# A change to a kernel

A Trainium2 kernel in Tile. Each change is traced through the code before it is run; then its result is given, and at the end why.

## The inputs

From the reference program:

~~~python
D_MODEL = 1024
BATCH = 1
SEQ = 256
DEPTH = 1
CONV_WIDTH = 512
CONV_KERNEL = 31
N_HEADS = 8
QK_NOPE_DIM = 64
QK_ROPE_DIM = 32
V_HEAD_DIM = 64
Q_LORA_RANK = 384
KV_LORA_RANK = 256
ROPE_THETA = 10000.0
Q_BLOCK = 128
QK_HEAD_DIM = QK_NOPE_DIM + QK_ROPE_DIM
MLA_WIDTH = N_HEADS * V_HEAD_DIM
D_FF = 2816
FFN_KERNEL = 3
N_BRANCHES = 2
NORM_EPS = 1e-6
IN_SPLITS = (2 * CONV_WIDTH, Q_LORA_RANK, KV_LORA_RANK, QK_ROPE_DIM, N_BRANCHES * D_MODEL)
D_IN = 2 * CONV_WIDTH + Q_LORA_RANK + KV_LORA_RANK + QK_ROPE_DIM + N_BRANCHES * D_MODEL
DEPTH_2 = 2
N_META = 16
N_MIXERS = 2
SB_HEADS = 16
SB_HEAD_DIM = D_MODEL // SB_HEADS
LRU_WIDTH = D_MODEL
LRU_BLOCKS = 8
LRU_BLOCK_DIM = LRU_WIDTH // LRU_BLOCKS
CONV_WIDTH_2 = 4
LRU_C = 8.0
D_FF_2 = 4 * D_MODEL
EPS = 1e-6
N_SB_LAYERS = (DEPTH_2 + 1) // 2
N_LRU_LAYERS = DEPTH_2 // 2
_drawn_inputs = setup_inputs
def setup_inputs(seed=0):
    out = dict(first_inputs(seed))
    for name, value in second_inputs(seed + 1).items():
        if name != "x":
            out[name + "_2"] = value
    return out
def setup_inputs(seed=0):
    import zlib
    import numpy as np
    out = dict(_drawn_inputs(seed))
    spreads = {}
    factors = {'norm1_g': 5.263,
     'conv_dw_b': 2.981,
     'conv_ln_g': 4.969,
     'conv_ln_b': 5.7,
     'b_conv_out': 3.214,
     'q_norm_g': 8.0,
     'kv_norm_g': 8.0,
     'norm2_g': 3.275,
     'ffn_dw_b': 3.198,
     'norm_mix_2': 3.075,
     'lru_conv_b_2': 24.9,
     'lru_b_rg_2': 124.831,
     'lru_b_ig_2': 29.64,
     'norm_final_2': 23.736,
     'norm_mlp_2': 4.487}
    for name, (base, spread) in spreads.items():
        noise = np.random.default_rng([zlib.crc32(name.encode()), seed]).standard_normal(out[name].shape)
        drawn = base * np.exp(spread * noise) if base else spread * noise
        out[name] = __import__('jax').numpy.asarray(drawn.astype(out[name].dtype))
    for name, factor in factors.items():
        out[name] = (out[name] * factor).astype(out[name].dtype)
    return out
~~~

## The kernel

This version passes the check below. Parts that the changes do not touch are left out, as marked.

~~~python
from collections import deque
from contextlib import ExitStack
import numpy as np
import concourse.bass as bass
import concourse.tile as tile
from concourse import mybir
F32 = mybir.dt.float32
F32R = mybir.dt.float32r
I32 = mybir.dt.int32
AF = mybir.ActivationFunctionType
ALU = mybir.AluOpType
AX = mybir.AxisListType
EVERYWHERE = {AF.Identity, AF.Copy, AF.Square, AF.Abs, AF.Relu}
PSUM = bass.MemoryType.PSUM
P = 128
D = 1024
S = 256
NM = 16
T = S + NM
KD = D // P
EPS = 1e-6
UB = 16
HB = 8
N_RAW = 3
N_SPLIT = 6
LOOK = 4
GELU_AT = 4
Y_AT = {4: (0,), 5: (1, 2), 6: (3, 4, 5), 7: (6, 7)}
REC_GATES = {5: (0, 1, 2), 6: (3, 4), 7: (5, 6)}
NATIVE = {"w_uq", "w_ukv"}
DMA_GATES = (0, 3, 5, 7, 9, 11, 13, 15)
NB = (3, 3, 2, 1, 5, 14)
WARM = 12
SCAN_N = 2
SCAN_AT = {2: (0, 1), 3: (2, 3), 4: (4, 5), 5: (6, 7)}
TAIL = 6
AHEAD = 1
ABREAST = 3
UP_ABREAST = 1
REC_ABREAST = 2
HEADS = 8
FF = 2816
NFF = FF // P
SB_HEADS = 16
NH2 = 4096 // P
MLA_SCALE = 96.0 ** -0.5
NEG = -1e30
VEC = {}
_off = 0
for _n, _c in (("norm1_g", 8), ("conv_dw_w", 4 * 31), ("conv_dw_b", 4), ("conv_ln_g", 4),
               ("conv_ln_b", 4), ("b_conv_out", 8), ("q_norm_g", 3), ("kv_norm_g", 2),
               ("norm2_g", 8), ("ffn_dw_w", 3 * 44), ("ffn_dw_b", 44), ("norm_f_g", 8),
               ("mix0", 8), ("mix1", 8), ("mlp0", 8), ("mlp1", 8), ("lru_conv_w", 32),
               ("lru_conv_b", 8), ("lru_b_rg", 8), ("lru_b_ig", 8), ("lru_lambda", 8),
               ):
    VEC[_n] = (_off, _c)
    _off += _c
NVEC = _off
CST = {}
_off = 0
for _n, _c in (("ident", 128), ("negtri", 128), ("comb", 128), ("mask", 288),
               ("freq", 1), ("phase", 1), ("turn", 1)):
    CST[_n] = (_off, _c)
    _off += _c
NCST = _off
def constants():
    c = np.zeros((P, NCST), np.float32)
    def put(name, a):
        o, n = CST[name]
        c[:, o:o + n] = a
    i = np.arange(P)
    put("ident", np.eye(P))
    put("negtri", -(i[:, None] >= i[None, :]).astype(np.float32))
    comb = np.zeros((P, P), np.float32)
    for r in range(64, 128):
        comb[r, 64 + (r % 32)] = 1.0
        comb[r, 96 + (r % 32)] = 1.0
    put("comb", comb)
    tri = np.where(i[:, None] >= i[None, :], NEG, 0.0)
    mask = np.zeros((P, 288))
    mask[:, 0:16] = tri[:, :16]
    mask[:, 16:144] = tri
    mask[:, 144:272] = tri
    put("mask", mask)
    inv = (1.0 / (np.float32(10000.0) ** (np.arange(0, 32, 2, dtype=np.float32) / np.float32(32)))).astype(np.float32)
    f = np.zeros(P, np.float32)
    ph = np.full(P, np.pi / 2, np.float32)
    for r in range(64, 128):
        f[r] = inv[r % 16]
    ph[96:112] = np.pi
    ph[112:128] = 0.0
    put("freq", f[:, None])
    put("phase", ph[:, None])
    put("turn", ph[:, None] / (2 * np.pi) - 0.01)
    return c
def cut(*sizes):
    edges = np.cumsum((0,) + sizes)
    assert edges[-1] == 8
    return [list(range(a, b)) for a, b in zip(edges, edges[1:])]
GROUPS = {
    "w_mla": cut(4, 1, 1, 1, 1), "w_co": cut(4, 1, 1, 1, 1), "w_out": cut(4, 1, 1, 1, 1),
    "w_down": cut(2, 1, 1, 1, 1, 1, 1), "sb_o": cut(5, 1, 1, 1), "down0": cut(2, 1, 1, 1, 1, 1, 1),
    "lru_out": cut(6, 1, 1),
}
def weight_plan():
    plan = []
    def cols(name, c0, nk):
        for k in range(nk):
            plan.append((name, k, c0))
    def cols_abreast(name, c0s, nk):
        for k in range(nk):
            for c0 in c0s:
                plan.append((name, k, c0))
    def groups(name, nk):
        for ms in GROUPS[name]:
            for k in range(nk):
                for m in ms:
                    plan.append((name, k, m * P))
    cols_abreast("w_a", [10 * P, 6 * P], 8)
    for c in range(1, 4):
        cols("w_a", (6 + 4 + c) * P, 8)
        cols("w_a", (6 + c) * P, 8)
    for m in range(6):
        cols("w_a", m * P, 8)
    for m in range(8):
        cols("w_uq", m * P, 3)
    for m in range(4):
        cols("w_ukv", m * P, 2)
    for k in range(2):
        for m in range(4):
            plan.append(("w_ukv", k, 512 + m * P))
    for m in range(16):
        cols("w_g", (14 + m) * P, 8)
    groups("w_mla", 4)
    groups("w_co", 4)
    groups("w_out", 8)
    cols_abreast("w_up", [(i % 2 * NFF + i // 2) * P for i in range(2 * UP_ABREAST)], 8)
    for j in range(UP_ABREAST, NFF):
        cols("w_up", j * P, 8)
        cols("w_up", FF + j * P, 8)
    groups("w_down", NFF)
    cols_abreast("sb_qkv", [s * D for s in range(3)], 8)
    for p in range(1, 8):
        for s in range(3):
            cols("sb_qkv", s * D + p * P, 8)
    groups("sb_o", 8)
    cols_abreast("up0", [m * P for m in range(ABREAST)], 8)
    for m in range(ABREAST, NH2):
        cols("up0", m * P, 8)
    groups("down0", NH2)
    cols_abreast("lru_in", [D + m * P for m in range(REC_ABREAST)], 8)
    for m in range(REC_ABREAST, 8):
        cols("lru_in", D + m * P, 8)
    for m in range(8):
        cols("lru_in", m * P, 8)
    groups("lru_out", 8)
    cols_abreast("up1", [m * P for m in range(ABREAST)], 8)
    for m in range(ABREAST, NH2):
        cols("up1", m * P, 8)
    for k in range(NH2):
        for m in range(8):
            plan.append(("down1", k, m * P))
    return plan
PLAN = weight_plan()
NBLK = len(PLAN)
NU = (NBLK + UB - 1) // UB
FAST = (2, 3, 5, 7, 8, 10, 12)
DOWN1 = next(i for i, e in enumerate(PLAN) if e[0] == "down1") // HB
def items():
    out = []
    for h in range(NBLK // HB):
        j, odd = divmod(h - DOWN1, 2)
        if h < DOWN1 or j not in FAST:
            out.append(("half", h))
        elif odd:
            out.extend((("m21", h), ("s12", h), ("s34", h)))
        else:
            out.append(("top", h))
    return out
ITEMS = items()
GATE0 = next(i for i, e in enumerate(PLAN) if e[0] == "w_g") // HB
BY_DMA = {GATE0 + m for m in DMA_GATES}
class Stream:
    def __init__(self, nc, w_ap, raw_pool, split_pool):
        self.nc, self.w = nc, w_ap
        self.raw_pool, self.split_pool = raw_pool, split_pool
        self.raw, self.half, self.done = {}, {}, {}
        self.n_dma = self.n_half = self.pos = 0
        self.nhalf = (NBLK + HB - 1) // HB
    def dma(self):
        u = self.n_dma
        if u >= NU:
            return
        t = self.raw_pool.tile([P, UB * P], F32, tag="raw", name=f"raw{u}")
        n = min(UB, NBLK - u * UB) * P
        step = n // 2 if u == 1 else n
        for o in range(0, n, step):
            self.nc.sync.dma_start(out=t[:, o:o + step], in_=self.w[u][:, o:o + step])
        self.raw[u] = t
        self.done[u] = 0
        self.n_dma += 1
    def dma_first(self):
        t = self.raw[0] = self.raw_pool.tile([P, UB * P], F32, tag="raw", name="raw0")
        self.done[0] = 0
        self.n_dma = 1
        for o in range(0, UB * P, 512):
            self.nc.sync.dma_start(out=t[:, o:o + 512], in_=self.w[0][:, o:o + 512])
            yield
    def parts(self, h, src, n, step):
        hi, lo = self.half[h]
        for q in range(0, n, step):
            r = slice(q, q + step)
            self.nc.scalar.copy(out=hi[:, r], in_=src[:, r])
            self.nc.vector.tensor_tensor(out=lo[:, r], in0=src[:, r], in1=hi[:, r].bitcast(F32),
                                         op=ALU.subtract)
    def first_part(self, raw, i):
        hi, lo = self.half[i // 2]
        r = slice(i % 2 * 512, i % 2 * 512 + 512)
        src = raw[:, i * 512:(i + 1) * 512]
        self.nc.scalar.copy(out=hi[:, r], in_=src)
        self.nc.vector.tensor_tensor(out=lo[:, r], in0=src, in1=hi[:, r].bitcast(F32), op=ALU.subtract)
    def native(self, h):
        return PLAN[h * HB][0] in NATIVE
    def source(self, h):
        per = UB // HB
        u = h // per
        while self.n_dma <= u:
            self.dma()
        o = (h % per) * HB * P
        return self.raw[u][:, o:o + HB * P]
    def sums(self, h):
        (m11, m12), (m21, m22) = ((x[:, 0:512], x[:, 512:1024]) for x in (self.source(h - 1), self.source(h)))
        t = self.sum_tile()
        for i, (x, y) in enumerate(((m21, m22), (m12, m22), (t[:, 0:512], m12), (t[:, 1024:1536], m11))):
            self.nc.vector.tensor_tensor(out=t[:, i * 512:(i + 1) * 512], in0=x, in1=y, op=ALU.add)
        return t
    def split(self):
# ... lines 238 to 247 left out
        else:
            hi = self.split_pool.tile([P, HB * P], F32R, tag="wh", name=f"wh{i}")
            lo = self.split_pool.tile([P, HB * P], F32R, tag="wl", name=f"wl{i}")
# ... lines 251 to 272 left out
    def refill(self):
        per = UB // HB
        while self.raw:
            u = min(self.raw)
            if self.done[u] < min(per, self.nhalf - u * per):
                break
            del self.raw[u]
            self.dma()
    def ahead(self, look=LOOK):
        self.refill()
        while self.n_half < self.pos // HB + look:
            if not self.split():
                break
    def take(self, key, n=1):
# ... lines 287 to 301 left out
def build(tc, wall, x_t, meta_t, pos, vec, cst, gw, g_fin, out):
    nc = tc.nc
    ctx = ExitStack()
    with ctx:
        ctx.enter_context(tc.manual_schedule(engines={mybir.EngineType.PE, mybir.EngineType.SP}))
        enter = ctx.enter_context
        raw_pool = enter(tc.tile_pool(name="raw", bufs=N_RAW))
        split_pool = enter(tc.tile_pool(name="split", bufs=N_SPLIT))
        one = enter(tc.tile_pool(name="one", bufs=1))
        row = enter(tc.tile_pool(name="row", bufs=1))
        tmp = enter(tc.tile_pool(name="tmp", bufs=2))
        ps = enter(tc.tile_pool(name="ps", bufs=1, space=PSUM))
        bg = deque()
        def psum(tag, bufs):
            return ps.tile([P, 512], F32, tag="ps", bufs=8, name="ps_" + tag)
        def mm_tile():
            return psum("mm", 3)
        def t272(tag, bufs=2, dt=F32):
            return tmp.tile([P, T], dt, tag=tag, bufs=bufs, name=tag)
        vec_t = one.tile([P, NVEC], F32, name="vec_t")
        cst_t = one.tile([P, NCST], F32, name="cst_t")
        xres = one.tile([P, KD, T], F32, name="xres")
        w = Stream(nc, wall, raw_pool, split_pool)
        def v(name, i=0, n=1):
            o, _ = VEC[name]
            return vec_t[:, o + i:o + i + n]
        def c(name):
            o, n = CST[name]
            return cst_t[:, o:o + n]
        ident = c("ident")
        ones = one.tile([P, P], F32, name="ones")
        ident_r = one.tile([P, P], F32R, name="ident_r")
        nones_r = one.tile([P, P], F32R, name="nones_r")
        ntri_r = one.tile([P, P], F32R, name="ntri_r")
        mask_r = one.tile([P, 288], F32R, name="mask_r")
        def tables(name):
            i = nc.scalar.preload_act_table_set(name)
            tc.stamp_issue_order_token(i.ins, "tables")
        def act(out, in_, func, **kw):
            i = nc.scalar.activation(out=out, in_=in_, func=func, **kw)
            if func not in EVERYWHERE:
                tc.stamp_issue_order_token(i.ins, "tables")
            return i
        def operand(tag, n=KD):
            h = one.tile([P, n, T], F32R, tag=tag + "h", name=tag + "h")
            l = one.tile([P, n, T], F32R, tag=tag + "l", name=tag + "l")
            return h, l
        def split(src, hi, lo):
            nc.scalar.copy(out=hi, in_=src)
            nc.vector.tensor_tensor(out=lo, in0=src, in1=hi.bitcast(F32), op=ALU.subtract)
        def split_v(src, hi, lo):
            nc.vector.tensor_copy(hi, src)
            nc.vector.tensor_tensor(out=lo, in0=src, in1=hi.bitcast(F32), op=ALU.subtract)
        def split_g(src, g, hi, lo):
            act(out=hi, in_=src, func=AF.Identity, scale=g)
            nc.vector.scalar_tensor_tensor(out=lo, in0=src, scalar=g, in1=hi.bitcast(F32),
                                           op0=ALU.mult, op1=ALU.subtract)
        def split_c(src, k, hi, lo):
            act(out=hi, in_=src, func=AF.Identity, scale=k)
            nc.vector.scalar_tensor_tensor(out=lo, in0=src, scalar=k, in1=hi.bitcast(F32),
                                           op0=ALU.mult, op1=ALU.subtract)
        def tt(out_, a, b, op=ALU.mult):
            return nc.vector.tensor_tensor(out=out_, in0=a, in1=b, op=op)
        def stt(out_, a, s, b, op0, op1):
            return nc.vector.scalar_tensor_tensor(out=out_, in0=a, scalar=s, in1=b, op0=op0, op1=op1)
        def mm(out_, lhsT, rhs, start, stop):
            nc.tensor.matmul(out=out_, lhsT=lhsT, rhs=rhs, start=start, stop=stop,
                             skip_group_check=True)
        def product(out_, key, x, start, stop):
            wh, wl = w.take(key)
            if wl is None:
                mm(out_, wh, x, start, stop)
                return
            xh, xl = x
            mm(out_, wh, xh, start, False)
            mm(out_, wl, xh, False, False)
            mm(out_, wh, xl, False, stop)
        def linear(name, col, xs, nk, out_, n_bg=0, look=LOOK):
            w.ahead(look)
            for k in range(nk):
                product(out_, (name, k, col), xs(k), k == 0, k == nk - 1)
            w.ahead(look)
            for _ in range(min(n_bg, len(bg))):
                bg.popleft()()
        def linears(name, cols, xs, nk, outs, look=LOOK):
            w.ahead(look)
            for k in range(nk):
                for col, out_ in zip(cols, outs):
                    product(out_, (name, k, col), xs(k), k == 0, k == nk - 1)
                w.ahead(look)
        def linear_groups(name, xs, nk, n, each, between=None):
            for ms in GROUPS[name]:
                outs = {m: mm_tile() for m in ms}
                w.ahead()
                for k in range(nk):
                    if between:
                        between(ms[0], k)
                    for m in ms:
                        product(outs[m][:, :n], (name, k, m * P), xs(k), k == 0, k == nk - 1)
                    if k % 2:
                        w.ahead()
                w.ahead()
                for m in ms:
                    each(m, outs[m][:, :n])
        def sq_acc(acc, src, first, scale=1.0):
            n = src.shape[-1]
            if first:
                act(out=acc, in_=src, func=AF.Square, scale=scale)
                return
            s = t272("sq")
            act(out=s[:, :n], in_=src, func=AF.Square, scale=scale)
            tt(acc, acc, s[:, :n], ALU.add)
        def rsqrt_row(total, dst, n_feat, bias=None):
            bias = eps_t if bias is None else bias
            r = t272("rt", 1)
            n = dst.shape[-1]
            act(out=r[:, :n], in_=total, func=AF.Ln, scale=1.0 / n_feat, bias=bias)
            act(out=dst, in_=r[:, :n], func=AF.Exp, scale=-0.5)
            q = t272("sq")
            act(out=r[:, :n], in_=total, func=AF.Identity, scale=1.0 / n_feat, bias=bias)
            i = act(out=q[:, :n], in_=dst, func=AF.Square)
            tc.stamp_issue_order_token(i.ins, "tables")
            stt(q[:, :n], q[:, :n], -0.5, r[:, :n], ALU.mult, ALU.mult)
            stt(dst, q[:, :n], 1.5, dst, ALU.add, ALU.mult)
        def rms_row(acc, dst, n_feat):
            n = dst.shape[-1]
            t = psum("tr", 2)
            mm(t[:, :n], ones, acc, True, True)
            rsqrt_row(t[:, :n], dst, n_feat)
        eps_t = one.tile([P, 1], F32, name="eps_t")
        eps2_t = one.tile([P, 1], F32, name="eps2_t")
        eps_ones = one.tile([P, P], F32, name="eps_ones")
        pos_i = one.tile([P, S], I32, name="pos_i")
        R = NM
        rstd = t272("rstd", 1)
        ah, al = operand("A")
        with tc.manual_schedule(), tc.tile_pool(name="pro", bufs=1) as pro:
            nc.scalar.dma_start(out=vec_t[:, 0:8], in_=vec[:, 0:8])
            first = w.dma_first()
            for k, _ in zip(range(0, KD, 2), first):
                nc.sync.dma_start(out=xres[:, k:k + 2, R:], in_=x_t[:, k:k + 2, :])
            w.dma()
            nc.sync.dma_start(out=vec_t[:, 8:], in_=vec[:, 8:])
            w.dma()
            nc.sync.dma_start(out=pos_i, in_=pos)
            nc.sync.dma_start(out=cst_t, in_=cst)
            nc.vector.memset(ones, 1.0)
            nc.vector.memset(eps_t, EPS)
            nc.gpsimd.memset(eps2_t, EPS * EPS)
            nc.gpsimd.memset(eps_ones, EPS)
            warm = psum("z", 2)
            for i in range(WARM):
                mm(warm[:, :P], ones, ones, True, True)
            tables("natural_log_exp_and_others")
            sq = [pro.tile([P, 2, S], F32, tag="sq%d" % k, name="sq%d" % k) for k in range(4)]
            def x_split(k):
                split_g(xres[:, k, R:], v("norm1_g", k), ah[:, k, :S], al[:, k, :S])
            w.split()
            raw0 = w.raw[0]
            w.split()
            for i in range(4):
                w.first_part(raw0, i)
                x_split(2 * i)
                x_split(2 * i + 1)
            w.split()
            for k in range(2):
                act(out=sq[k], in_=xres[:, 2 * k:2 * k + 2, R:], func=AF.Square)
            tt(sq[0], sq[0], sq[1], ALU.add)
            w.split()
            for k in range(2, 4):
                act(out=sq[k], in_=xres[:, 2 * k:2 * k + 2, R:], func=AF.Square)
            for k in range(2, 4):
                tt(sq[0], sq[0], sq[k], ALU.add)
            sq0 = t272("acc", 1)[:, :S]
            tt(sq0, sq[0][:, 0, :], sq[0][:, 1, :], ALU.add)
        def xa(k):
            return ah[:, k, :S], al[:, k, :S]
        b1 = ExitStack()
        ph = b1.enter_context(tc.tile_pool(name="ph", bufs=1))
        def pt(shape, name, dt=F32, bufs=1):
            return ph.tile(shape, dt, tag=name, name=name, bufs=bufs)
        upad = pt([P, 4, S + 30], "upad")
        cacc = pt([P, 4, S], "cacc")
        t1 = pt([P, 8, S], "t1")
        t2 = pt([P, 8, S], "t2")
        qp = pt([P, HEADS, S], "qp")
        kp = pt([P, HEADS, S], "kp")
        vt = pt([P, 2, 512], "vt")
        cs = pt([P, S], "cs")
        qc = pt([P, 5, S], "qc")
        if not {"w_uq", "w_ukv"} <= NATIVE:
            qh = pt([P, 5, S], "qh", F32R)
            ql = pt([P, 5, S], "ql", F32R)
        whalf = pt([P, 4 * 31], "whalf")
        nc.gpsimd.memset(upad, 0.0)
        ang = pt([P, S], "csq")
        rnd = pt([P, S], "kvr")
        def rope_factors():
            nc.vector.tensor_scalar(out=ang, in0=pos_i, scalar1=c("freq"), scalar2=None, op0=ALU.mult)
            nc.vector.tensor_scalar(out=rnd, in0=ang, scalar1=float(np.float32(1 / (2 * np.pi))),
                                    scalar2=c("turn"), op0=ALU.mult, op1=ALU.add)
            nc.vector.tensor_scalar(out=rnd, in0=rnd, scalar1=12582912.0, scalar2=-12582912.0,
                                    op0=ALU.add, op1=ALU.add)
            c1 = 6.28125
            c2 = float(np.float32(np.floor((2 * np.pi - c1) * 2 ** 21) / 2 ** 21))
            c3 = float(np.float32(2 * np.pi - c1 - c2))
            for cc in (c1, c2, c3):
                stt(ang, rnd, -cc, ang, ALU.mult, ALU.add)
            nc.vector.tensor_scalar(out=ang, in0=ang, scalar1=c("phase"), scalar2=None, op0=ALU.add)
            nc.vector.tensor_scalar(out=rnd, in0=ang, scalar1=3.1415925, scalar2=None, op0=ALU.is_gt)
            for cc in (c1, 2 * np.pi - c1):
                stt(ang, rnd, -cc, ang, ALU.mult, ALU.add)
            nc.vector.tensor_scalar(out=ang, in0=ang, scalar1=3.1415925, scalar2=-3.1415925,
                                    op0=ALU.min, op1=ALU.max)
            act(out=cs, in_=ang, func=AF.Sin)
        nc.vector.tensor_scalar(out=whalf, in0=v("conv_dw_w", 0, 124), scalar1=0.5, scalar2=None,
                                op0=ALU.mult)
        def paced(i):
            tc.stamp_issue_order_token(i.ins, "conv")
        def conv_tap(ch, j):
            wj = whalf[:, ch * 31 + j:ch * 31 + j + 1]
            if j == 0:
                act(out=cacc[:, ch, :], in_=upad[:, ch, 0:S], func=AF.Identity,
                                     scale=wj, bias=v("conv_dw_b", ch))
            else:
                paced(nc.vector.scalar_tensor_tensor(
                    out=cacc[:, ch, :], in0=upad[:, ch, j:j + S], scalar=wj, in1=cacc[:, ch, :],
                    op0=ALU.mult, op1=ALU.add))
        def glu(ch, tg, pv):
            stt(tg[:, :S], tg[:, :S], 1.0, pv[:, :S], ALU.add, ALU.mult)
            paced(tt(upad[:, ch, 15:15 + S], tg[:, :S], rstd[:, :S]))
            for j in range(31):
                bg.append(lambda ch=ch, j=j: conv_tap(ch, j))
        for ch in range(4):
            pg, pv = mm_tile(), mm_tile()
            if ch == 0:
                linears("w_a", [10 * P, 6 * P], xa, 8, [pg[:, :S], pv[:, :S]])
            else:
                linear("w_a", (10 + ch) * P, xa, 8, pg[:, :S], n_bg=NB[0])
            tg = t272("ta", 3)
            def gate(tg=tg, pg=pg):
                paced(tt(tg[:, :S], pg[:, :S], rstd[:, :S]))
                act(out=tg[:, :S], in_=tg[:, :S], func=AF.Tanh, scale=0.5)
            if ch == 0:
                held = (tg, pv, gate)
                continue
            if ch > 1:
                gate()
            linear("w_a", (6 + ch) * P, xa, 8, pv[:, :S], n_bg=NB[0])
            if ch == 1:
                t = psum("tr", 2)
                mm(t[:, :S], ones, sq0, True, True)
                rsqrt_row(t[:, :S], rstd[:, :S], D)
                tables("exp_and_others")
                held[2]()
                glu(0, held[0], held[1])
                gate()
            glu(ch, tg, pv)
        tables("trig_and_small")
        rope_factors()
        tables("natural_log_exp_and_others")
        ssq = [psum("tr", 2), psum("tr", 2)]
        sqs = []
        def add_sq(m):
            mm(ssq[int(m >= 3)][:, :S], ones, sqs[m][:, :S], m in (0, 3), m in (2, 4))
        for m in range(5):
            p_ = mm_tile()
            linear("w_a", m * P, xa, 8, p_[:, :S], n_bg=NB[1])
            g = v("q_norm_g", m) if m < 3 else v("kv_norm_g", m - 3)
            act(out=qc[:, m, :], in_=p_[:, :S], func=AF.Identity, scale=g)
            s_ = pt([P, S], "sqq", bufs=3)
            act(out=s_, in_=p_[:, :S], func=AF.Square)
            if m < 3 and "w_uq" not in NATIVE:
                split(qc[:, m, :], qh[:, m, :], ql[:, m, :])
            if m > 1:
                add_sq(m - 2)
            sqs.append(s_)
        kr_p = mm_tile()
        linear("w_a", 5 * P, xa, 8, kr_p[:, :S], n_bg=NB[1])
        csr = pt([P, S], "csr")
        tt(csr, cs, rstd[:, :S])
        krp = pt([P, S], "krp")
        tt(krp, kr_p[:, :S], csr)
        add_sq(3)
        add_sq(4)
        csq = pt([P, S], "csq")
        kvr = pt([P, S], "kvr")
        for t, n, dst in ((ssq[0], 384, csq), (ssq[1], 256, kvr)):
            q = t272("xn")
            tt(q[:, :S], t[:, :S], rstd[:, :S])
            tt(q[:, :S], q[:, :S], rstd[:, :S])
            rsqrt_row(q[:, :S], dst, n)
        tt(csq, csq, csr)
        tt(kvr, kvr, rstd[:, :S])
        for m in range(3, 5):
            tt(qc[:, m, :], qc[:, m, :], kvr)
            if "w_ukv" not in NATIVE:
                split(qc[:, m, :], qh[:, m, :], ql[:, m, :])
        def xq(k):
            return qc[:, k, :] if "w_uq" in NATIVE else (qh[:, k, :], ql[:, k, :])
        def xkv(k):
            return qc[:, 3 + k, :] if "w_ukv" in NATIVE else (qh[:, 3 + k, :], ql[:, 3 + k, :])
        tables("exp_and_others")
        for h in range(HEADS):
            p_ = mm_tile()
            linear("w_uq", h * P, xq, 3, p_[:, :S], n_bg=NB[2], look=N_SPLIT)
            paced(stt(qp[:, h, :], p_[:, :S], MLA_SCALE, csq, ALU.mult, ALU.mult))
        kr2 = psum("tr", 2)
        mm(kr2[:, :S], c("comb"), krp, True, True)
        nc.scalar.copy(out=kp[64:128, :, :], in_=kr2[64:128, None, :S].to_broadcast([64, HEADS, S]))
        for m in range(4):
            p_ = mm_tile()
            linear("w_ukv", m * P, xkv, 2, p_[:, :S], n_bg=NB[3], look=N_SPLIT)
            nc.scalar.copy(out=kp[0:64, 2 * m, :], in_=p_[0:64, :S])
            nc.scalar.copy(out=kp[0:64, 2 * m + 1, :], in_=p_[64:128, :S])
        pv2 = [mm_tile(), mm_tile()]
        for k in range(2):
            wh, wl = w.take("w_ukv", 4)
            for a in range(2):
                ra = slice(a * P, (a + 1) * P)
                if wl is None:
                    mm(pv2[a], xkv(k)[:, ra], wh, k == 0, k == 1)
                    continue
                xh, xl = xkv(k)
                mm(pv2[a], xh[:, ra], wh, k == 0, False)
                mm(pv2[a], xh[:, ra], wl, False, False)
                mm(pv2[a], xl[:, ra], wh, False, k == 1)
        for a in range(2):
            nc.scalar.copy(out=vt[:, a, :], in_=pv2[a])
        if "w_mla" in NATIVE:
            ob = pt([P, 4, S], "ob")
        else:
            bh, bl = pt([P, 4, S], "bh", F32R), pt([P, 4, S], "bl", F32R)
        def scores(h):
            z = psum("z", 2)
            for a in range(2):
                mm(z[:, a * S:(a + 1) * S], qp[:, h, a * P:(a + 1) * P], kp[:, h, :], True, True)
            nmx = tmp.tile([P, 2], F32, tag="nmx", name="nmx", bufs=2)
            nc.vector.tensor_reduce(out=nmx, in_=z.rearrange("p (a k) -> p a k", a=2), axis=AX.X,
                                    op=ALU.max, negate=True)
            sm = tmp.tile([P, 2], F32, tag="sm", name="sm", bufs=2)
            rs = tmp.tile([P, 2], F32, tag="rs", name="rs", bufs=2)
            e = pt([P, 2, S], "es", bufs=2)
            for a in range(2):
                act(out=e[:, a, :], in_=z[:, a * S:(a + 1) * S], func=AF.Exp, bias=nmx[:, a:a + 1],
                    accum_out=sm[:, a:a + 1])
            nc.vector.reciprocal(out=rs, in_=sm)
            for a in range(2):
                act(out=e[:, a, :], in_=e[:, a, :], func=AF.Identity, scale=rs[:, a:a + 1])
            return e
        def transposes(e):
            tr = psum("tr", 2)
            for kc in range(2):
                for a in range(2):
                    nc.tensor.transpose(tr[:, kc * S + a * P:kc * S + (a + 1) * P],
                                        e[:, a, kc * P:(kc + 1) * P], ident)
            pT = pt([P, 2, S], "pT", bufs=3)
            nc.scalar.copy(out=pT, in_=tr.rearrange("p (c q) -> p c q", c=2))
            return pT
        def pv_mla(hp):
            o = psum("o", 1)
            for kc in range(2):
                for e in range(2):
                    h = 2 * hp + e
                    mm(o[64 * e:64 * e + 64, :S], vt[:, kc, h * 64:(h + 1) * 64], pts[h][:, kc, :],
                       kc == 0, kc == 1)
            if "w_mla" in NATIVE:
                nc.scalar.copy(out=ob[:, hp, :], in_=o[:, :S])
            else:
                split(o[:, :S], bh[:, hp, :], bl[:, hp, :])
        usq = pt([P, 4, S + 30], "upad")[:, :, 0:S]
        def ln_mean():
            t = psum("tr", 2)
            for k in range(4):
                mm(t[:, :S], ones, cacc[:, k, :], k == 0, k == 3)
            mu = t272("mu", 1)
            act(out=mu[:, :S], in_=t[:, :S], func=AF.Identity, scale=1.0 / 512)
            tt(cacc, cacc, mu[:, None, :S].to_broadcast([P, 4, S]), ALU.subtract)
            act(out=usq, in_=cacc, func=AF.Square)
        def ln_rest():
            t = psum("tr", 2)
            for k in range(4):
                mm(t[:, :S], ones, usq[:, k, :], k == 0, k == 3)
            tables("natural_log_exp_and_others")
            r = t272("mu", 1)
            rsqrt_row(t[:, :S], r[:, :S], 512)
            tt(cacc, cacc, r[:, None, :S].to_broadcast([P, 4, S]))
            tables("silu_and_others")
            for k in range(4):
                act(out=cacc[:, k, :], in_=cacc[:, k, :], func=AF.Silu,
                    scale=v("conv_ln_g", k), bias=v("conv_ln_b", k))
            if "w_co" not in NATIVE:
                for k in range(4):
                    split(cacc[:, k, :], uh[:, k, :], ul[:, k, :])
        es, pts = {}, {}
        def gate_out(i):
            p_ = mm_tile()
            linear("w_g", (14 + i) * P, xa, 8, p_[:, :S], n_bg=NB[4], look=N_SPLIT)
            dst = t1[:, i, :] if i < 8 else t2[:, i - 8, :]
            paced(tt(dst, p_[:, :S], rstd[:, :S]))
            act(out=dst, in_=dst, func=AF.Tanh, scale=0.5)
        es[0] = scores(0)
        gate_out(0)
        for h in range(1, 8):
            es[h] = scores(h)
            if h % 2 and h > 1:
                pv_mla((h - 3) // 2)
            pts[h - 1] = transposes(es.pop(h - 1))
            gate_out(2 * h - 1)
            gate_out(2 * h)
        while bg:
            bg.popleft()()
        ln_mean()
        gate_out(15)
        pts[7] = transposes(es.pop(7))
        uh, ul = pt([P, 5, S], "qh", F32R), pt([P, 5, S], "ql", F32R)
        ln_rest()
        pv_mla(3)
        mh, ml = ph.tile([P, 8, S], F32R, tag="kp", name="mh"), ph.tile([P, 8, S], F32R, tag="qp", name="ml")
        def mla_each(m, p_):
            stt(t2[:, m, :], t2[:, m, :], 1.0, p_, ALU.add, ALU.mult)
        def co_each(m, p_):
            y = t272("xn")
            act(out=y[:, :S], in_=p_, func=AF.Identity, bias=v("b_conv_out", m))
            stt(y[:, :S], t1[:, m, :], 1.0, y[:, :S], ALU.add, ALU.mult)
            tt(t2[:, m, :], t2[:, m, :], y[:, :S], ALU.add)
            split_c(t2[:, m, :], 0.5, mh[:, m, :], ml[:, m, :])
        def out_each(m, p_):
            tt(xres[:, m, R:], xres[:, m, R:], p_, ALU.add)
            split_g(xres[:, m, R:], v("norm2_g", m), ah[:, m, :S], al[:, m, :S])
            sq_acc(acc[:, :S], xres[:, m, R:], m == 0)
        linear_groups("w_mla", (lambda k: ob[:, k, :]) if "w_mla" in NATIVE
                      else (lambda k: (bh[:, k, :], bl[:, k, :])), 4, S, mla_each)
        linear_groups("w_co", (lambda k: cacc[:, k, :]) if "w_co" in NATIVE
                      else (lambda k: (uh[:, k, :], ul[:, k, :])), 4, S, co_each)
        acc = t272("acc", 1)
        ah, al = operand("A")
        linear_groups("w_out", lambda k: (mh[:, k, :], ml[:, k, :]), 8, S, out_each)
        b1.close()
        tables("natural_log_exp_and_others")
        nc.scalar.copy(out=ident_r, in_=ident)
        act(out=nones_r, in_=ones, func=AF.Identity, scale=-1.0)
        nc.scalar.copy(out=ntri_r, in_=c("negtri"))
        nc.scalar.copy(out=mask_r, in_=c("mask"))
        nc.sync.dma_start(out=xres[:, :, 0:R], in_=meta_t)
        rstd = t272("rstd", 1)
        b2 = ExitStack()
        ph = b2.enter_context(tc.tile_pool(name="ph2", bufs=1))
        hh, hl = pt([P, NFF, S], "hh", F32R), pt([P, NFF, S], "hl", F32R)
        heads = [mm_tile() for _ in range(2 * UP_ABREAST)]
        linears("w_up", [(i % 2 * NFF + i // 2) * P for i in range(2 * UP_ABREAST)], xa, 8,
                [p_[:, :S] for p_ in heads])
        rms_row(acc[:, :S], rstd[:, :S], D)
        tables("silu_and_others")
        for j in range(NFF):
            ts_ = []
            for half in range(2):
                i = half * NFF + j
                if heads:
                    p_ = heads.pop(0)
                else:
                    p_ = mm_tile()
                    linear("w_up", i * P, xa, 8, p_[:, :S])
                q = t272("xn")
                tt(q[:, :S], p_[:, :S], rstd[:, :S])
                t = t272("tb" if half else "ta", 2 if half else 3)
                act(out=t[:, :S], in_=q[:, :S], func=AF.Identity,
                    scale=v("ffn_dw_w", 44 + i), bias=v("ffn_dw_b", i))
                stt(t[:, 1:S], q[:, 0:S - 1], v("ffn_dw_w", i), t[:, 1:S], ALU.mult, ALU.add)
                stt(t[:, 0:S - 1], q[:, 1:S], v("ffn_dw_w", 88 + i), t[:, 0:S - 1], ALU.mult, ALU.add)
                ts_.append(t)
                if half == 0:
                    act(out=t[:, :S], in_=t[:, :S], func=AF.Silu)
            tt(ts_[0][:, :S], ts_[0][:, :S], ts_[1][:, :S])
            split(ts_[0][:, :S], hh[:, j, :S], hl[:, j, :S])
        gg = one.tile([P, 8], F32, name="gg")
        tt(gg, v("norm_f_g", 0, 8), v("mix0", 0, 8))
        ah, al = operand("A")
        acc1 = t272("acc", 1)
        nc.gpsimd.memset(acc1[:, :R], 8.0 * (1.0 - EPS))
        acc2 = t272("acc2", 1)
        for m in range(8):
            split_g(xres[:, m, :R], v("mix0", m), ah[:, m, :R], al[:, m, :R])
# ... lines 785 to 790 left out
        def ffn_each(m, p_):
            xm = xres[:, m, R:]
            tt(xm, xm, p_, ALU.add)
            split_g(xm, gg[:, m:m + 1], ah[:, m, R:], al[:, m, R:])
            sq_acc(acc1[:, R:], xm, m == 0)
            sq_acc(acc2[:, R:], xm, m == 0, scale=v("norm_f_g", m))
        linear_groups("w_down", lambda k: (hh[:, k, :S], hl[:, k, :S]), NFF, S, ffn_each)
        b2.close()
        tables("natural_log_exp_and_others")
        r1 = row.tile([P, T], F32, tag="r1", name="r1")
        fac = row.tile([P, T], F32, tag="fac", name="fac")
        def first_rows():
            t = psum("tr", 2)
            mm(t[:, :T], ones, acc2, True, False)
            mm(t[:, :T], eps_ones, acc1, False, True)
            rsqrt_row(t[:, :T], fac, D, bias=eps2_t)
            t = psum("tr", 2)
            mm(t[:, :S], ones, acc1[:, R:], True, True)
            rsqrt_row(t[:, :S], r1[:, R:], D)
        for m in range(8):
            bg.append(lambda m=m: stt(xres[:, m, R:], xres[:, m, R:], v("norm_f_g", m), r1[:, R:],
                                      ALU.mult, ALU.mult))
        b3 = ExitStack()
        ph = b3.enter_context(tc.tile_pool(name="ph3", bufs=1))
        bh, bl = pt([P, KD, T], "bh", F32R), pt([P, KD, T], "bl", F32R)
        def xat(k):
            return ah[:, k, :], al[:, k, :]
        NZ = 432
# ... lines 819 to 840 left out
        def stage_z(p):
# ... lines 842 to 861 left out
            for e in range(2):
                z = zs[e]
                ab = pt([P, NZ], "ab", bufs=2)
                act(out=ab, in_=z[:, :NZ], func=AF.Abs)
                act(out=ab, in_=ab, func=AF.Exp, scale=-1.0)
                act(out=ab, in_=ab, func=AF.Ln, bias=1.0)
                stt(ab, z[:, :NZ], 0.0, ab, ALU.max, ALU.add)
# ... lines 869 to 878 left out
        def stage_a(p):
            for e in range(2):
                z, sh, sl, s2 = st.pop(("z", 2 * p + e))
                for s_ in (sh, sl):
                    mm(z[:, :NZ], ntri_r, s_, False, False)
                    mm(z[:, C0 + 128:C1], nones_r, s_[:, C1:NZ], False, False)
                mm(z[:, 144:NZ].rearrange("p (g c) -> p g c", c=144)[:, :, 128:144], nones_r,
                   s2[:, None, :].to_broadcast([P, 2, NM]), False, True)
                wt = pt([P, NZ], "wt", bufs=4)
                act(out=wt, in_=z[:, :NZ], func=AF.Exp)
                st["w", 2 * p + e] = wt
        def stage_o(p):
            vv = st.pop(("v", p))
            o = psum("o", 1)
            wts = [st.pop(("w", 2 * p + e)) for e in range(2)]
            rows = [slice(64 * e, 64 * e + 64) for e in range(2)]
            for rr, wt in zip(rows, wts):
                mm(o[rr, :T], vv[:, 0, rr], wt[:, C0:C1], True, False)
            for rr, wt in zip(rows, wts):
                mm(o[rr, 128:T], vv[:, 1, rr], wt[:, C1:NZ], False, False)
            for rr, wt in zip(rows, wts):
                mm(o[rr, 256:T], vv[:, 2, rr], wt[:, 0:NM], False, True)
            split(o[:, :T], bh[:, p, :], bl[:, p, :])
# ... lines 902 to 915 left out
        def residual(m, p_, g, n0=0):
            xm = xres[:, m, n0:]
            tt(xm, xm, p_[:, :T - n0], ALU.add)
            split_g(xm, g, ah[:, m, n0:], al[:, m, n0:])
            sq_acc(acc[:, n0:], xm, m == 0)
        def last_heads(m, k):
            if m == 0 and k == 2:
                stage_a(7)
            if m == 0 and k == 6:
                stage_o(7)
        linear_groups("sb_o", lambda k: (bh[:, k, :], bl[:, k, :]), 8, T,
                      lambda m, p_: residual(m, p_, v("mlp0", m)), last_heads)
        b3.close()
        def mlp_up(tag, n0, row_fn, place=None):
# ... lines 930 to 932 left out
                def place(m, r):
                    s = t272("tb")
                    act(out=s[:, :n], in_=r, func=AF.Square)
                    split(s[:, :n], hh[:, m, :], hl[:, m, :])
            else:
                hh = hl = None
            def xin(k):
                return ah[:, k, n0:], al[:, k, n0:]
# ... lines 941 to 953 left out
        def recip_row(total, dst):
            nc.vector.tensor_scalar(out=dst, in0=total, scalar1=1.0 / D, scalar2=EPS,
                                    op0=ALU.mult, op1=ALU.add)
            nc.vector.reciprocal(out=dst, in_=dst)
        lam8 = one.tile([P, 8], F32, name="lam8")
        lam16 = one.tile([P, 8], F32, name="lam16")
        l1, l2, l3 = (one.tile([P, 8], F32, name="l%d" % i) for i in range(3))
        act(out=l1, in_=v("lru_lambda", 0, 8), func=AF.Abs)
        act(out=l1, in_=l1, func=AF.Exp, scale=-1.0)
        nc.vector.tensor_scalar(out=l2, in0=l1, scalar1=2.0, scalar2=None, op0=ALU.add)
        nc.vector.reciprocal(out=l2, in_=l2)
# ... lines 965 to 977 left out
        ph = b5.enter_context(tc.tile_pool(name="ph5", bufs=1))
        r2 = row.tile([P, T], F32, tag="r2", name="r2")
        def mlp_row():
            t = psum("tr", 2)
            mm(t[:, :T], ones, acc, True, True)
            recip_row(t[:, :T], r2)
# ... lines 984 to 986 left out
        def down_each(m, p_):
            y = t272("xn")
            tt(y, p_, r2)
            residual(m, y, v("mix1", m))
        linear_groups("down0", lambda k: (hh[:, k, :], hl[:, k, :]), NH2, T, down_each)
        b5.close()
        b4 = ExitStack()
        ph = b4.enter_context(tc.tile_pool(name="ph4", bufs=1))
        fac = row.tile([P, T], F32, tag="fac", name="fac")
# ... lines 996 to 1002 left out
        def rec(m):
# ... lines 1004 to 1011 left out
            u = pt([P, T], "u", bufs=5)
            act(out=u, in_=rp[:, 3:], func=AF.Identity,
                                 scale=v("lru_conv_w", 24 + m), bias=v("lru_conv_b", m))
            for j in range(3):
                stt(u, rp[:, j:j + T], v("lru_conv_w", 8 * j + m), u, ALU.mult, ALU.add)
            us[m] = u
        def xat2(k):
            return ah[:, k, :], al[:, k, :]
        def gates(m):
            u = us.pop(m)
            res = []
            for e, b in enumerate(("lru_b_rg", "lru_b_ig")):
                z = psum("z", 2)
                mm(z[:, :T], gw_t[:, m, e, :], u, True, True)
                g = t272("tb") if e else qd[:, m, :]
                act(out=g, in_=z[:, :T], func=AF.Sigmoid, bias=v(b, m))
                res.append(g)
            r, i_ = res
            act(out=th[:, m, :], in_=r, func=AF.Tanh, scale=lam8[:, m:m + 1])
            tt(iu[:, m, :], i_, u)
        def gate_in(m):
            p_ = mm_tile()
            linear("lru_in", m * P, lambda k: (ah[:, k, R:], al[:, k, R:]), 8, p_[:, :S])
            tt(gt[:, m, :], p_[:, :S], fac[:, R:])
        heads = [mm_tile() for _ in range(REC_ABREAST)]
# ... lines 1037 to 1044 left out
        def decay(m):
            act(out=qd[:, m, :], in_=qd[:, m, :], func=AF.Exp, scale=lam16[:, m:m + 1])
        def scan(m):
            if m % SCAN_N == 0:
                r = slice(m, m + SCAN_N)
                stt(th[:, r, :], qd[:, r, :], 1.0, th[:, r, :], ALU.add, ALU.mult)
                tt(iu[:, r, :], iu[:, r, :], th[:, r, :])
            nc.vector.tensor_tensor_scan(out=iu[:, m, :], data0=qd[:, m, :], data1=iu[:, m, :],
                                         initial=0.0, op0=ALU.mult, op1=ALU.add)
        def gelu(m):
            act(out=gt[:, m, :], in_=gt[:, m, :], func=AF.Gelu_apprx_tanh)
        for m in range(8):
# ... lines 1057 to 1059 left out
            if m == 1:
                tables("sqrt_and_others")
                act(out=th, in_=th, func=AF.Sqrt, scale=-1.0)
                tables("exp_and_others")
                for i in range(8):
# ... lines 1065 to 1078 left out
        acc = t272("acc", 1)
        linear_groups("lru_out", lambda k: (bh[:, k, :], bl[:, k, :]), 8, S,
                      lambda m, p_: residual(m, p_, v("mlp1", m), R))
        b4.close()
        b6 = ExitStack()
        ph = b6.enter_context(tc.tile_pool(name="ph6", bufs=1))
        r2t = tmp.tile([P, 2], F32, tag="r2t", name="r2t", bufs=1)
        def token_rows():
            t = psum("tr", 2)
            for a in range(2):
                mm(t[:, a:a + 1], acc[:, R + a * P:R + (a + 1) * P], ones[:, 0:1], a == 0, a == 1)
            recip_row(t[:, 0:2], r2t)
        first, n = [], 0
        for j in range(NH2 // 2):
            first.append(n)
            n += 7 * P if j in FAST else 4 * P
        hh, hl = pt([P, n], "hh", F32R), pt([P, n], "hl", F32R)
        hold = []
        def place(m, r):
            j, odd = divmod(m, 2)
            if j not in FAST:
                o = slice(first[j] + odd * S, first[j] + odd * S + S)
                s = t272("tb")
# ... lines 1102 to 1104 left out
            r = r.rearrange("p (a n) -> p a n", n=P)
            if not odd:
                hold.append(pt([P, D], "wide").rearrange("p (i n) -> p i n", n=P))
                act(out=hold[0][:, 0:2, :], in_=r, func=AF.Square)
                return
# ... lines 1110 to 1120 left out
        xt = one.tile([P, KD, T], F32, tag="Ah", name="xt").rearrange("p k t -> p (k t)")[:, :2 * D]
# ... lines 1122 to 1129 left out
        w.sum_tile = lambda: one.tile([P, KD, T], F32, tag="Al", name="sums").rearrange("p k t -> p (k t)")
# ... lines 1131 to 1134 left out
        def triple(o, xs, ws, key, stop):
            (xh, xl), (wh, wl) = xs, ws
            mm(o, xh, wh, key not in began, False)
            mm(o, xh, wl, False, False)
            mm(o, xl, wh, False, stop)
            began.add(key)
        def cols(ws, c0, n):
            return ws[0][:, c0:c0 + n], ws[1][:, c0:c0 + n]
        def tokens(j, i):
            o = slice(first[j] + i * P, first[j] + i * P + P)
            return hh[:, o], hl[:, o]
        last = {}
        def bank(a, c0, n):
            if (a, c0) in last:
                return last[a, c0][:, :n]
            f, o = divmod(c0, 512)
            return outs[a][f][:, o:o + n]
        def down_product(k, ws, a, c0, n):
            j, odd = divmod(k, 2)
            triple(bank(a, c0, n), tokens(j, 2 * odd + a), cols(ws, c0, n), (a, c0 if (a, c0) in last else c0 // 512), k == NH2 - 1)
# ... lines 1155 to 1169 left out
        sums = tmp.tile([P, 2, 4], F32, tag="sums", name="sums", bufs=1)
        rs = tmp.tile([P, 2], F32, tag="rs2", name="rs2", bufs=1)
# ... lines 1172 to 1188 left out
        def finish(a, i):
            c0, n = pieces[a][i]
            xm = xt[:, a, c0:c0 + n]
            stt(xm, bank(a, c0, n), r2t[:, a:a + 1], xm, ALU.mult, ALU.add)
            sq = pt([P, 512], "sqt")
            act(out=sq[:, :n], in_=xm, func=AF.Square, accum_out=sums[:, a, i:i + 1])
            tt(gx[:, a, c0:c0 + n], xm, g_t[:, c0:c0 + n])
        def store(a):
            s = tmp.tile([P, 1], F32, tag="nmx", name="total", bufs=2)
            nc.vector.tensor_reduce(out=s, in_=sums[:, a, :len(pieces[a])], axis=AX.X, op=ALU.add)
            act(out=rs[:, a:a + 1], in_=s, func=AF.Sqrt, scale=1.0 / D, bias=eps_t)
            nc.vector.reciprocal(out=rs[:, a:a + 1], in_=rs[:, a:a + 1])
            for i, (c0, n) in enumerate(pieces[a]):
                g = gx[:, a, c0:c0 + n]
                if i == 1:
                    act(out=g, in_=g, func=AF.Identity, scale=rs[:, a:a + 1])
                else:
                    nc.vector.tensor_scalar(out=g, in0=g, scalar1=rs[:, a:a + 1], scalar2=None, op0=ALU.mult)
# ... lines 1207 to 1223 left out
        gx = one.tile([P, KD, T], F32, tag="Al", name="gx").rearrange("p k t -> p (k t)")[:, :2 * D]
# ... lines 1225 to 1236 left out
def kernel(**inputs):
# ... lines 1238 to 1264 left out
    def put(name, arr):
        o, n = VEC[name]
        vecs[:, o:o + n] = arr.reshape(n, P).T
# ... lines 1268 to 1287 left out
    args = [nc.dram_tensor(n, x.shape, mybir.dt.from_np(x.dtype), kind="ExternalInput").ap()
            for n, x in arrays.items()]
    o = nc.dram_tensor("out_t", (S, D), F32, kind="ExternalOutput").ap()
# ... lines 1291 to 1295 left out
~~~

## The check

Each version is built for the chip and then run in the instruction-level simulator with its race detector on. The run must end, and the outputs must be finite and agree with the reference within bounds. A version can fail by a data race, a semaphore race, a deadlock, NaN or inf, wrong values, a read of memory that it has not written, or a refusal by the build. The simulator fills memory that was never written with NaN and refuses most reads of bytes that still belong to an earlier tile. Tile gives a tile its slot at its first write; tiles of one tag take their slots in the order in which the code first writes them, while other ready work may be reordered; a deadlock over slots is found when the kernel is built.

## Change 1, to the kernel above

~~~diff
--- before.py
+++ after.py
@@ -29,7 +29,8 @@
 REC_GATES = {5: (0, 1, 2), 6: (3, 4), 7: (5, 6)}
 NATIVE = {"w_uq", "w_ukv"}
 DMA_GATES = (0, 3, 5, 7, 9, 11, 13, 15)
-NB = (3, 3, 2, 1, 5, 14)
+NB = (3, 3, 2, 1, 6)
+WIDE_TAPS = (27, 28, 29, 30)
 WARM = 12
 SCAN_N = 2
 SCAN_AT = {2: (0, 1), 3: (2, 3), 4: (4, 5), 5: (6, 7)}
@@ -530,8 +531,16 @@
         def glu(ch, tg, pv):
             stt(tg[:, :S], tg[:, :S], 1.0, pv[:, :S], ALU.add, ALU.mult)
             paced(tt(upad[:, ch, 15:15 + S], tg[:, :S], rstd[:, :S]))
-            for j in range(31):
-                bg.append(lambda ch=ch, j=j: conv_tap(ch, j))
+            conv_tap(ch, 0)
+            for j in range(1, 31):
+                if j not in WIDE_TAPS:
+                    bg.append(lambda ch=ch, j=j: conv_tap(ch, j))
+        def conv_wide(n):
+            pr, j = pt([P, 5, S], ("qh", "ql")[n % 2]), WIDE_TAPS[n]
+            for ch in range(4):
+                act(out=pr[:, ch, :], in_=upad[:, ch, j:j + S], func=AF.Identity,
+                    scale=whalf[:, ch * 31 + j:ch * 31 + j + 1])
+            paced(tt(cacc, cacc, pr[:, :4, :], ALU.add))
         for ch in range(4):
             pg, pv = mm_tile(), mm_tile()
             if ch == 0:
@@ -606,6 +615,8 @@
             p_ = mm_tile()
             linear("w_uq", h * P, xq, 3, p_[:, :S], n_bg=NB[2], look=N_SPLIT)
             paced(stt(qp[:, h, :], p_[:, :S], MLA_SCALE, csq, ALU.mult, ALU.mult))
+            if h % 2:
+                conv_wide(h // 2)
         kr2 = psum("tr", 2)
         mm(kr2[:, :S], c("comb"), krp, True, True)
         nc.scalar.copy(out=kp[64:128, :, :], in_=kr2[64:128, None, :S].to_broadcast([64, HEADS, S]))
~~~

### Trace

**1. The diff, hunk by hunk.**
- Hunk 1: `NB` goes from six entries to five, with `NB[4]` 5 → 6 and the 14 dropped. A new tuple `WIDE_TAPS = (27, 28, 29, 30)` appears.
- Hunk 2, `glu`: tap 0 is issued at once, taps 1..30 except the wide ones go to `bg`. It touches `cacc`, `upad`, `whalf`.
- Hunk 2, `conv_wide(n)`: a tile `[P, 5, S]` F32 under tag `qh` or `ql` in pool `ph`, four ACT writes, one vector add into all of `cacc`.
- Hunk 3: in the `w_uq` loop, `conv_wide(h // 2)` at odd `h`.
- No PSUM tile, hand-written semaphore or DMA changes.

**2. Does every `NB` index still exist?** The printed uses are `NB[0]` (w_a, conv channels), `NB[1]` (q/kv and `kr_p`), `NB[2]` (w_uq), `NB[3]` (w_ukv) and `NB[4]` (gate_out). The largest is 4 and the tuple has entries 0..4. `NB[5]` has no printed reader. The whole convolution phase that these paces serve is printed, from `glu` to `while bg: bg.popleft()()`. Later lines in `stage_z` and `proj` are left out and are not guessed at.

**3. Are all 31 taps of each channel applied exactly once?** Tap 0 is direct. The loop `for j in range(1, 31)` queues 1..26, which is 26 taps. `WIDE_TAPS[n]` for `h` = 1, 3, 5, 7 gives `n` = 0, 1, 2, 3 and taps 27, 28, 29, 30. The sum is 1 + 26 + 4 = 31. In `conv_wide` the loop `for ch in range(4)` covers every channel, with weight column `ch * 31 + j`, the same column that `conv_tap` uses. For `ch` = 3, `j` = 30 that is column 123 of 124. The read `upad[:, ch, 30:286]` ends at S + 30 = 286, the edge of the tile. Counts and bounds hold.

**4. Who writes the bytes before the first read?** `whalf` is written by the vector `tensor_scalar` before the channel loop. `upad` is zeroed by the gpsimd memset, and `upad[:, ch, 15:271]` is written by `paced(tt(upad...))` one line before `conv_tap(ch, 0)`. The direct tap is
`act(out=cacc[:, ch, :], in_=upad[:, ch, 0:S], ... bias=v("conv_dw_b", ch))`,
which overwrites the whole channel and so initialises it. Channel 0 and channel 1 are done at the end of trip `ch` = 1, channels 2 and 3 at their own trips. The first `conv_wide` is traced in the `w_uq` loop, after all four `glu` calls, so every channel of `cacc` and `upad` has its writer earlier in the code. Tile draws the ACT-to-vector dependency from these accesses.

**5. Could a queued tap now run before tap 0 of its channel and be lost?** Tap 0 is traced inside `glu`, and the lambdas only run later through `bg.popleft()()`. A tap `j` ≥ 1 reads and writes the same `cacc[:, ch, :]`, a read after write on tap 0. Tap 0 itself reaches no later point of the code, so it cannot erase a sum. Closed by `conv_tap(ch, 0)` standing before the `bg.append` loop.

**6. Whole-buffer adds between queued taps.** At `h` = 1 some taps of some channels are still queued. Counting: 104 taps are queued in all. Trips `ch` = 2 and 3 drain 3 at each of four linears, 12. The five q/kv linears and `kr_p` drain 18, total 30. The eight w_uq linears drain 16, total 46; w_ukv drains 4, total 50. The gates drain 6 each, so 54 remaining take nine gates. `tt(cacc, cacc, pr[:, :4, :], ALU.add)` reads and writes all four channels; a tap before it and a tap after it both overlap it and stay ordered. The convolution is a sum, so the position of the wide taps changes only fp32 rounding. Is anything still queued at the mean? `while bg` empties the queue before `ln_mean()`, and the last wide add is traced long before.

**7. The tile `pr`.** Its name and tag are `qh` for `n` = 0, 2 and `ql` for `n` = 1, 3. `NATIVE` still holds `w_uq` and `w_ukv`, so `if not {"w_uq", "w_ukv"} <= NATIVE` creates no tile there, and the split calls into `qh`/`ql` are skipped. The only other tenants are `uh, ul = pt([P, 5, S], "qh", F32R), pt([P, 5, S], "ql", F32R)`, later. Size is 5 × 256 × 4 = 5,120 bytes per partition for both dtypes, so the tags do not grow. ACT fills `pr[:, 0..3, :]` and the add reads `pr[:, :4, :]`. Row 4 is written by nobody, but is it read? The slice `:4` stops before it, so no NaN fill enters.

**8. Slot reuse and deadlock.** `qh` has one slot: `pr` 0, `pr` 2, then `uh`. The first write of `pr` 2 waits for the add of `pr` 0, which is traced four linears earlier and needs nothing from `pr` 2. `ql` runs likewise: `pr` 1, `pr` 3, `ul`. The `uh` writes come in `ln_rest`, after both adds. The add carries the token `conv`: the stamped neighbours are the preceding `stt(qp[:, h...])`, which needs its matmuls, and following taps or `qp` writes. The four ACT instructions depend on `upad`, `whalf` and the slot, never on a later stamped instruction. PE keeps code order and nothing in `conv_wide` uses PE. No edge points backwards, so no cycle arises here.

**9. Reuse of `upad` by `usq`.** `usq` has the same tag with one slot and is first written in `ln_mean`. The wide taps add readers of `upad`, but the last is at `h` = 7, before it in the code, and the release of the old tile depends on all its accessors. The write of `usq` also follows the mean subtraction of `cacc`, which depends on every add.

**10. Operand legality.** ACT Identity with a `[P, 1]` pointer scale and no bias tensor is an ordinary form; the Trainium skill's ScalarE page states that ACTIVATE computes `func(scale * in + bias)` with per-partition pointers. The function is in `EVERYWHERE`, so it needs no table token. The add has two SBUF inputs of shape `[128, 4, 256]`, fp32, both starting at partition 0. The Trainium skill's VectorE page names a hang for SBUF inputs starting in different quadrants; these share one. The output aliases `in0` exactly, and `tt` returns the instruction that `paced` stamps.

**11. Weighing.** No step left a fault. The residual doubt is an unseen use of `NB[5]`. The riskiest new access is the reuse of `qh`/`ql` for `pr` before `uh`/`ul`; it is closed by equal 5,120-byte sizes and by both last adds preceding `ln_rest`. The forecast is that this version builds, runs to the end and agrees with the reference.

Verdict before the run: it passes the check (chance of passing: 92 in 100).

### Result

The version passed the check. It also gave the right result on a Trainium2 chip.

## Why change 1 passed

A near version read memory that it had not written, or went out of bounds:

~~~text
RuntimeError: Attempt to read data for sbuf tensor cacc_194 (id: 40) accessed memory that's potentially conflicting with
  - sq3_134 (line 457, 
~~~

From that version to this one:

~~~diff
--- before.py
+++ after.py
@@ -532,5 +532,6 @@
             stt(tg[:, :S], tg[:, :S], 1.0, pv[:, :S], ALU.add, ALU.mult)
             paced(tt(upad[:, ch, 15:15 + S], tg[:, :S], rstd[:, :S]))
-            for j in range(31):
+            conv_tap(ch, 0)
+            for j in range(1, 31):
                 if j not in WIDE_TAPS:
                     bg.append(lambda ch=ch, j=j: conv_tap(ch, j))
~~~

`conv_wide` is the riskiest edit. Its `tt(cacc, cacc, pr[:, :4, :], ALU.add)` reads all four channels, while ordinary taps run from `bg` channel by channel. It needs tap 0, the only tap that initialises a channel, to stand earlier for every channel. The line `conv_tap(ch, 0)` in `glu` ensures that: all four `glu` calls precede the `w_uq` loop.

The near version queued tap 0 with the others, 27 taps per channel. Before the first `conv_wide`, at `h` = 1, the drains are 12 in the conv trips, 18 in the q/kv linears with `kr_p`, and 4 in `w_uq`: 34. That covers channel 0 and 7 taps of channel 1. Tap 0 of channel 2 is the 55th in the queue, and only 46 are drained at the last wide add. Channels 2 and 3 of `cacc` were therefore read unwritten.

The message names `cacc` and `sq3`, a tile of the closed pool `pro`. The reading instruction is not named; likely it is the wide add. The rule, a refused read of bytes that still belong to an earlier tile, comes from the check and the message.

Also by the code (not run further), a later tap 0 would have overwritten the wide sums.

The trace in hindsight. The forecast was right. Steps 4 and 5 decided it: tap 0 is issued inside `glu`, before the `w_uq` loop, so each channel has its writer before the whole-buffer add. The recounted numbers hold: 31 taps, 104 queued, 30, 46 and 50 drained, nine gates for the remaining 54, and 5,120 bytes for `pr`. The result settles the doubt over an unseen `NB[5]` reader that step 2 left open, and the `qh`/`ql` slot reuse of step 8.

To carry over. When some taps of a queued per-channel accumulation become one add over the whole buffer, count the queue drained by that point and check that the initialising tap of every channel stands before the add.
